# A change to a kernel

A Trainium2 kernel in raw Bass. Each change is traced through the code before it is run; then its result is given, and at the end why.

## The inputs

From the reference program:

~~~python
D_MODEL = 1024
BATCH = 1
SEQ = 512
DEPTH = 2
CTX_LEN = 256
GRID_W = 64
HEAD_DIM = 64
N_HEADS_A = (D_MODEL // 2) // HEAD_DIM
N_KV_A = N_HEADS_A // 4
GQA_GROUP = N_HEADS_A // N_KV_A
WINDOW = 128
BLOCK = 128
BAND = BLOCK + 2 * WINDOW
CONV_CH = D_MODEL // 4
CONV_W = 3
DIFF_DIM = 32
N_HEADS_C = (D_MODEL // 4) // (2 * DIFF_DIM)
N_EXPERTS = 16
EXPERT_FF = D_MODEL
CAPACITY_FACTOR = 2
ROPE_THETA = 10000.0
EPS = 1e-6
NEG_INF = -1e30
A_Q = N_HEADS_A * HEAD_DIM
A_KV = N_KV_A * HEAD_DIM
C_QK = N_HEADS_C * 2 * DIFF_DIM
C_V = N_HEADS_C * 2 * DIFF_DIM
PROJ_SPLITS = (A_Q, A_KV, A_KV, CONV_CH, CONV_CH, CONV_CH, C_QK, C_QK, C_V)
PROJ_DIM = A_Q + 2 * A_KV + 3 * CONV_CH + 2 * C_QK + C_V
MIX_DIM = A_Q + CONV_CH + C_V
kernel_name = 'hybrid_parallel_heads_ec_moe_dit'
_drawn_inputs = setup_inputs
def setup_inputs(seed: int = 0) -> dict:
    key = jax.random.key(seed)
    ks = jax.random.split(key, 20)
    D = D_MODEL
    f32 = jnp.float32
    def nrm(k, shape, s):
        return jax.random.normal(k, shape, f32) * s
    return {
        'x': nrm(ks[0], (BATCH, SEQ, D), 1.0),
        'c': nrm(ks[1], (BATCH, D), 1.0),
        'ctx': nrm(ks[2], (BATCH, CTX_LEN, D), 1.0),
        'c_ctx': nrm(ks[3], (D,), 1.0),
        'w_ada': nrm(ks[4], (DEPTH, D, 6 * D), 0.5 * D ** -0.5),
        'b_ada': nrm(ks[5], (DEPTH, 6 * D), 0.02),
        'norm1': 1.0 + nrm(ks[6], (DEPTH, D), 0.02),
        'norm2': 1.0 + nrm(ks[7], (DEPTH, D), 0.02),
        'w_in': nrm(ks[8], (DEPTH, D, PROJ_DIM), D ** -0.5),
        'w_out': nrm(ks[9], (DEPTH, MIX_DIM, D), MIX_DIM ** -0.5),
        'attn_sink': nrm(ks[10], (DEPTH, N_HEADS_A), 0.5),
        'conv_w': nrm(ks[11], (DEPTH, CONV_W, CONV_CH), CONV_W ** -0.5),
        'diff_lambda': nrm(ks[12], (DEPTH, 4, DIFF_DIM), 0.1),
        'diff_subln': 1.0 + nrm(ks[13], (DEPTH, 2 * DIFF_DIM), 0.02),
        'router': nrm(ks[14], (DEPTH, D, N_EXPERTS), D ** -0.5),
        'w_gate': nrm(ks[15], (DEPTH, N_EXPERTS, D, EXPERT_FF), D ** -0.5),
        'w_up': nrm(ks[16], (DEPTH, N_EXPERTS, D, EXPERT_FF), D ** -0.5),
        'w_down': nrm(ks[17], (DEPTH, N_EXPERTS, EXPERT_FF, D), EXPERT_FF ** -0.5),
        'norm_final': 1.0 + nrm(ks[18], (D,), 0.02),
    }
def setup_inputs(seed=0):
    import zlib
    import numpy as np
    out = dict(_drawn_inputs(seed))
    spreads = {}
    factors = {'norm1': 5.367,
     'norm2': 6.235,
     'attn_sink': 8.0,
     'diff_subln': 190.915,
     'norm_final': 23.819,
     'diff_lambda': 2.739}
    for name, (base, spread) in spreads.items():
        noise = np.random.default_rng([zlib.crc32(name.encode()), seed]).standard_normal(out[name].shape)
        drawn = base * np.exp(spread * noise) if base else spread * noise
        out[name] = __import__('jax').numpy.asarray(drawn.astype(out[name].dtype))
    for name, factor in factors.items():
        out[name] = (out[name] * factor).astype(out[name].dtype)
    return out
~~~

## The kernel

This version passes the check below. Parts that the changes do not touch are left out, as marked.

~~~python
import math
from contextlib import ExitStack
import numpy as np
import concourse.bass as bass
from concourse import mybir
F32 = mybir.dt.float32
F32R = mybir.dt.float32r
BF16 = mybir.dt.bfloat16
U32 = mybir.dt.uint32
ALU = mybir.AluOpType
ACT = mybir.ActivationFunctionType
AX_X = mybir.AxisListType.X
AX_XY = mybir.AxisListType.XY
P = 128
# ... lines 15 to 18 left out
RING = 12
SLOT = 2048
# ... lines 21 to 48 left out
def small_columns(c, c_ctx, norm1, norm2, conv_w, diff_subln, b_ada, attn_sink, diff_lambda):
    rows = [a.reshape(-1, P) for a in (c, c_ctx, norm1, norm2, conv_w, np.tile(diff_subln, (1, 2)), b_ada)]
    flat = [np.broadcast_to(a.reshape(1, -1), (P, a.size)) for a in (attn_sink, diff_lambda)]
    return np.ascontiguousarray(np.concatenate([a.T for a in rows] + flat, 1))
def build_program(nc, x, ctx, w_ada, w_adat, c_rows, w_in, w_out, router, w_gate, w_up, w_down, norm_final, small_in, rope, numbers, out):
    DEPTH, D = w_ada.shape[0], x.shape[2]
# ... lines 55 to 59 left out
    NB = NX + NC
    T = NB * P
    KD = D // P
    NE = router.shape[3]
    F = w_gate.shape[5]
    KF = F // P
    CAPX, CAPC = CAPACITY_FACTOR * SEQ // NE, CAPACITY_FACTOR * CTX // NE
    CAP = CAPX + CAPC
    HW = D // (2 * HEAD)
    NKV = HW // 4
    PAIRS = HW // 2
    HD = D // (8 * DIFF)
    NG = 2 * HD
    assert (D, F, KD, NX, NC, NE, HW, HD, PROJ) == (1024, 1024, 8, 4, 2, 16, 8, 4, 2304)
    assert (CAPX, CAPC) == (64, 32)
    UNITS_E = 12
    es = ExitStack()
    def sb(name, shape, dt=F32):
        return es.enter_context(nc.sbuf_tensor(name, shape, dt))
    def sem(name):
        return es.enter_context(nc.semaphore(name))
    res = nc.dram_tensor("residual", (T, D), F32, kind="Internal").ap()
    xnd = nc.dram_tensor("normed_rows", (T, D), F32, kind="Internal").ap()
# ... lines 83 to 89 stand in the diff
        ap = arena[:, off:off + n]
        if len(dims) == 2:
            ap = ap.rearrange("p (a b) -> p a b", a=dims[0])
        return ap
    hT = area(0, 8, T)
    convo = area(6144, 2, T)
    products = area(6144, 3 * D // 2).bitcast(BF16).rearrange("p (a k) -> p a k", a=3)
    qT = area(BIG, 4, T)
    kTd = area(BIG + 3072, 2, T)
    v_sb = area(BIG + 4608, NB, P)
    qd = [area(BIG + 5376, 2, T), ring[:, 9, 0:2 * T].rearrange("p (c m) -> p c m", c=2)]
    vd_sb = area(BIG + 6912, NB, 256)
    kd = area(BIG + 8448, 4, T // 2)
    KEY_HALVES = [(0, 1, 4), (2, 3, 5)]
    NPROB = 6
    prob = [area(BIG + 9984 + 769 * n, 769) for n in range(NPROB)]
    PT = [area(BIG + 14598, 6, P), area(BIG + 15366, 6, P)]
    PT += [ring[:, 11, 768 * n:768 * n + 768].rearrange("p (a m) -> p a m", a=6) for n in range(2)]
    dout = ring[:, 10, 0:2 * T].rearrange("p (c m) -> p c m", c=2)
    WK = BIG + 14592
    ropet = area(WK, NX, 192)
    rtmp = area(WK + 768, 512)
    rq = [area(WK + 1280 + 512 * n, 512) for n in range(2)]
    kraw = area(WK + 2304, P)
    rk = [area(WK + 2432 + 2 * P * n, 2 * P) for n in range(2)]
    kprod = area(WK + 2944, P)
    PADX, PADC = SEQ + 2, CTX + 2
    upad = area(BIG + 16134, 2, PADX + PADC)
    n_x = [area(BIG + 8448 + D * n, D) for n in range(3)]
    n_n = [area(BIG + 8448 + 3072 + D * n, D) for n in range(2)]
    n_j = area(BIG + 8448 + 5120, D)
    o_x = [area(BIG + D * n, D) for n in range(3)]
    o_n = [area(BIG + 3072 + D * n, D) for n in range(2)]
    o_h = [area(BIG + 5120 + D * n, 8, P) for n in range(2)]
    g1row = [area(BIG + 7168, D), area(BIG + 8192, D)]
    o_t = area(BIG + 9216, D)
    held = [area(8192 + D * t, D) for t in range(NX)]
    h_n = [area(BIG + 9216 - D * n, D) for n in range(2)]
    MOE1 = BIG + 5120
    onehot = area(BIG + 4608, NX * P)
# ... lines 130 to 146 stand in the diff
    masks = sb("masks", [P, 2, P], BF16)
    halves = sb("halves", [P, 2])
    dms = sb("dms", [P, 3, NB, 2, 2])
    LISTS = 80
    sel = sb("sel", [P, NE])
    eps = sb("eps", [P, 1])
    small = sb("small", [P, SMALL])
    pack = small[:, 0:62]
    bcol = small[:, 62:158].rearrange("p (l k) -> p l k", l=DEPTH)
    sinkb = small[:, 158:SMALL].rearrange("p (l h) -> p l h", l=DEPTH)
    cs = sb("cs", [P, KD, 32])
    modrow = sb("modrow", [P, 512])
    lgpart = [modrow[:, P * n:P * n + P] for n in range(2)]
    modsum = sb("modsum", [P, 4, 2])
    mod = sb("mod", [P, DEPTH, 48, 2])
    acol = sb("acol", [P, DEPTH, 2, KD, 2])
    lamr = arena[:, 0:LAMBDAS]
    lamp = sb("lamp", [P, DEPTH, 2, DIFF])
    lam2 = sb("lam2", [P, DEPTH, 2])
    nlam = sb("nlam", [P, DEPTH])
    sublc = sb("sublc", [P, DEPTH])
    stat = sb("stat", [P, 3, NB])
    smx = sb("smx", [P, 3, 8])
# ... lines 170 to 195 left out
    where = {}
    def plan(key, srcs):
        where[key] = len(units)
# ... lines 199 to 202 left out
        order = [0, 1, 2, 6, 7, 8, 3, 5, 4]
# ... lines 204 to 214 left out
    for l in range(DEPTH):
# ... lines 216 to 221 left out
        turn = RING + len(EXTRA[l])
        plan(("exp", l), [None for m in range(UNITS_E * NE) if m % turn < RING])
    ada_stream = [u for lg in ADA_REST for u in ada_units(*lg)]
    ada_free = sem("ada_free")
    ada_landed = [sem(f"ada_landed{s}") for s in range(ADA_SLOTS)]
    long_sum = sem("long_sum")
    long_landed = [sem(f"long_landed{s}") for s in range(LONG_SLOTS)]
    s_crow = sem("c_rows_loaded")
    s_crs = sem("c_rows_silu")
    s_crd = sem("silu_row_stored")
    s_mod = sem("mod_complete")
    free = sem("ring_free")
    landed = [sem(f"ring_landed{s}") for s in range(RING)]
    extra_landed = [sem(f"extra_landed{s}") for s in range(EARLY[1] + len(LATE))]
    TURN = [RING + len(x) for x in EXTRA]
    def long_place(l, m):
        turn, u = divmod(m, TURN[l])
        if u < RING:
            n = where[("exp", l)] + u
            return ring[:, n % RING, :], landed[n % RING], 16 * (n // RING + 1 + turn)
        x = u - RING
        at = EXTRA[l][x]
        if l == 0:
# ... lines 245 to 250 stand in the diff
    def slot(n, k):
        return ring[:, n % RING, :].rearrange("p (k m) -> p k m", k=k)
    def long_slot(l, j):
        return ring[:, (where[("wout", l)] + j) % RING, :].rearrange("p (a k) -> p a k", a=2)
    def c_row(l, s):
        return long_slot(l, LONG_SLOTS)[:, s, :]
    def long_streams(l):
        return 2 if l < DEPTH - 1 else 1
    def long_summed(l, units):
        return long_sum, sum(LONG_CHUNKS * long_streams(j) for j in range(l)) + 2 * units * long_streams(l)
    LONG_A = [(0, 0, 3, 4, 4, 5, 8, 7), (0, 2, 2, 3, 3, 3, 4, 4)]
    LONG_D = [(7, 7, 7, 6, 6, 0, 0), (3, 3, 3, 2, 0, 0, 0)]
    for l in range(DEPTH):
        assert sum(LONG_A[l]) + sum(LONG_D[l]) == LONG_CHUNKS * long_streams(l)
    def arrive(e, n):
        e.wait_ge(landed[n % RING], 16 * (n // RING + 1))
    s_const = sem("const_made")
    s_cload = sem("const_loaded")
    s_rout = sem("router_loaded")
    s_lamr = sem("lambdas_loaded")
    s_cs = sem("silu_ready")
    s_row = sem("ada_row")
    s_adaT = sem("ada_transposed")
# ... lines 274 to 280 left out
    s_nf = sem("final_gain_loaded")
# ... lines 282 to 300 left out
    def nq(l):
        return NB if l < DEPTH - 1 else NX
# ... lines 303 to 369 left out
    def signals(l):
# ... lines 371 to 374 left out
        s |= dict.fromkeys("qe qde x1 ort orc oxn ot od oa lp lc lg".split(), n)
        s |= dict.fromkeys("S nm exp".split(), 16 * n)
# ... lines 377 to 384 left out
        s |= dict.fromkeys("xt xm xs gc silu he th hs yg".split(), NE)
# ... lines 386 to 394 left out
        s |= {f"stn{j}": 16 * len(range(j, n, 2)) for j in range(2)}
# ... lines 396 to 405 left out
    LS = [Layer(l) for l in range(DEPTH)]
# ... lines 407 to 412 left out
    def lam_init(l):
        return 0.8 - 0.6 * math.exp(-0.3 * l)
# ... lines 415 to 420 left out
    def rows_landed(l, t):
        if l and t < 3:
            return lead_in[t], 16 * l
        return LS[l](f"nx{t % 3}", 16 * (t // 3 + (l == 0)))
    def done_a(l, t):
        return LS[l]("pa", t + 1) if t < NB - 1 else (free, spent(where[("winA", l)]) + 3)
    def done_b(l, t):
        return LS[l]("pb", t + 1) if t < NB - 1 else (free, spent(where[("winD", l)]) + 3)
    def conv_done(l, j, part):
        if part == "main":
            if l < DEPTH - 1:
                return LS[l]("cm", j + 1)
            if j % 2 == 0:
                return LS[l]("cm", j // 2 + 1)
        elif j % 2 == 0:
            return LS[l]("cx", j // 2 + 1)
        return free, spent(where[("winC", l, j // 2)]) + 1
    def done_o(l, t):
        return LS[l]("po", t + 1) if t < nq(l) - 1 else (free, spent(where[("wout", l)]) + 4)
    GATE0, UP, GATE, DOWN, DOWN_LAST = 0, 4, 8, 12, 8
    PAIR_LOOPS = (NE - 2) // 2
    def unit_no(l, e, m):
        return e * UNITS_E + (spent(where[("exp", l)]) + m)
# ... lines 444 to 457 left out
    def _(sp):
        def load(n):
            if n >= RING:
                sp.wait_ge(free, spent(n) - RING + 1)
            src, k = units[n]
            sp.dma_start(slot(n, k), src).then_inc(landed[n % RING], 16)
        def load_long_ada(l, u):
            if u >= LONG_SLOTS:
                sp.wait_ge(*long_summed(l, u - LONG_SLOTS + 1))
            sp.dma_start(long_slot(l, u % LONG_SLOTS), w_adat[l, u]).then_inc(long_landed[u % LONG_SLOTS], 16)
        n = 0
        sp.dma_start(small[:], small_in[:, 0:SMALL]).then_inc(s_cload, 16)
        for l in range(DEPTH):
            base = where[("exp", l)]
            while n < base:
                if l and n == where[("winA", l)] + 3:
                    sp.wait_ge(*LS[l - 1]("sc", 16 * NE))
                    sp.wait_ge(*LS[l - 1]("sk", 16 * NE))
                    for j in range(3):
                        sp.dma_start(n_x[j], res[toks(j), :]).then_inc(lead_in[j], 16)
                    for j in range(3):
                        sp.wait_ge(*rows_landed(l, j))
                if n == where[("winD", l)]:
                    sp.wait_ge(free, spent(where[("wout", l)] + LONG_SLOTS) - RING + 1)
                    if l == 0:
                        sp.dma_start(long_slot(l, LONG_SLOTS),
                                     c_rows.rearrange("(a s) k -> a s k", a=1).broadcast_to([P, 2, D])).then_inc(s_crow, 16)
                    else:
                        sp.wait_ge(s_crd, 16)
                        sp.dma_start(c_row(l, 0), silu_row.broadcast_to([P, D])).then_inc(s_crow, 16)
                    for u in range(LONG_SLOTS):
                        load_long_ada(l, u)
                if n == where[("wout", l)]:
                    for u in range(LONG_SLOTS, LONG_UNITS):
                        load_long_ada(l, u)
                    sp.wait_ge(*long_summed(l, LONG_UNITS))
                    if l == 0:
                        sp.wait_ge(s_crd, 16)
                        sp.wait_ge(ada_free, len(ada_stream))
                if l == DEPTH - 1 and n == where[("wout", l)] + 3:
                    sp.wait_ge(*LS[l]("S", 8 * nq(l)))
                load(n)
                n += 1
            wv = [w[l] for w in (w_gate, w_up, w_down)]
            sp.wait_ge(*LS[l]("AV", 6 * nq(l)))
            sp.wait_ge(*LS[l]("dnorm", 2 * nq(l)))
            def load_long(which, expert, m0):
                for q in range(4):
                    m = m0 + q
                    dst, sem_of, _ = long_place(l, m)
                    if m < RING:
                        sp.wait_ge(free, spent(base) + m + 1 - RING)
                    elif m >= TURN[l]:
                        sp.wait_ge(free, spent(base) + m + 1 - TURN[l])
                    if m == RING + EARLY[l]:
                        sp.wait_ge(free, spent(where[("wout", l)]) + 4)
                        if l < DEPTH - 1:
                            sp.wait_ge(*LS[l]("ot", nq(l)))
                            for j in range(3):
                                sp.wait_ge(*LS[l](f"stx{j}", 16 * len(range(j, nq(l), 3))))
                            for j in range(2):
                                sp.wait_ge(*LS[l](f"stn{j}", 16 * len(range(j, nq(l), 2))))
                    sp.dma_start(dst.rearrange("p (k n) -> p k n", k=2), wv[which][expert, q]).then_inc(sem_of, 16)
            m = 0
            for e in range(NE):
                for which, expert in ([(0, 0)] if e == 0 else []) + [(1, e)] + (
                        [(0, e + 1)] if e < NE - 1 else []) + [(2, e)]:
                    load_long(which, expert, m)
# ... lines 526 to 531 stand in the diff
        sp.wait_ge(s_end, 16 * NX)
    @block.gpsimd
    def _(pool):
        pool.memset(ident[:], 0.0)
        pool.memset(identb[:], 0.0)
        pool.memset(masks[:], 0.0)
        pool.memset(sel[:], 0.0)
        pool.memset(eps[:], EPS)
        pool.memset(cs[:], 0.0)
        pool.memset(vpad[:], 0.0)
        pool.memset(rout[:], 0.0)
        pool.memset(perch[:], 0.0)
        pool.memset(afft[:], -1.0)
        plink(pool, pool.memset(ipad[:], 0.0))
        for t in (ident, identb):
            pool.affine_select(out=t[:], in_=t[:], compare_op=ALU.not_equal, fill=1.0, base=0,
                               pattern=[[-1, P]], channel_multiplier=1)
        pool.affine_select(out=masks[:, 0, :], in_=masks[:, 0, :], compare_op=ALU.is_ge, fill=MASKED, base=0,
                           pattern=[[1, P]], channel_multiplier=-1)
        pool.affine_select(out=masks[:, 1, :], in_=masks[:, 1, :], compare_op=ALU.is_ge, fill=MASKED, base=0,
                           pattern=[[-1, P]], channel_multiplier=1)
        plink(pool, pool.affine_select(out=sel[:], in_=sel[:], compare_op=ALU.not_equal, fill=1.0, base=0,
                                       pattern=[[-1, NE]], channel_multiplier=1))
        plink(pool, pool.affine_select(out=sel[:], in_=sel[:], compare_op=ALU.not_equal, fill=1.0, base=-32,
# ... lines 556 to 560 left out
        for l in range(DEPTH):
            L = LS[l]
# ... lines 563 to 566 left out
            if l:
                pool.wait_ge(*LS[l - 1]("sc", 16 * NE))
                pool.wait_ge(*LS[l - 1]("sk", 16 * NE))
# ... lines 570 to 576 left out
            if l == 0:
                pool.wait_ge(s_crs, 1)
                pool.dma_start(silu_row, c_row(0, 0)[0:1, :]).then_inc(s_crd, 16)
                for m, (src, k) in enumerate(ada_stream):
                    if m < ADA_SLOTS:
                        pool.wait_ge(free, ADA_SLOT + ADA_STRIDE * m + 1)
# ... lines 583 to 589 left out
                    p0 = prob[u % NPROB][:, 0:st.keys]
                    pool.tensor_scalar(p0, p0, smx[:, 2, u % 8:u % 8 + 1], None, ALU.mult).then_inc(L["first"], 1)
            tq = nq(l) * P
            pool.wait_ge(*L("mix", 2 * nq(l)))
            pool.tensor_tensor(sqd[:, :, 0:tq], dout[:, :, 0:tq], dout[:, :, 0:tq], ALU.mult).then_inc(L["dsq"], 1)
            pool.wait_ge(*L("AV", 6 * nq(l)))
            for t in range(3):
                pool.dma_start(row_x(l, t), rows(t)).then_inc(L[f"ox{t % 3}"], 16)
            if l == DEPTH - 1:
                pool.wait_ge(*L("ox0", 16))
                pool.dma_start(row_x(l, 3), rows(3)).then_inc(L["ox0"], 16)
            for t in range(nq(l)):
                if l < DEPTH - 1:
                    pool.wait_ge(*L("x1", t + 1))
                    pool.dma_start(res[toks(t), :], o_x[t % 3]).then_inc(L[f"stx{t % 3}"], 16)
                pool.wait_ge(*L("oxn", t + 1))
                pool.dma_start(xnd[toks(t), :], row_n(l, t)).then_inc(L[f"stn{t % 2}"], 16)
                if l < DEPTH - 1 and t + 3 < nq(l):
                    pool.wait_ge(*L(f"stx{t % 3}", 16 * (t // 3 + 1)))
                    pool.dma_start(o_x[t % 3], rows(t + 3)).then_inc(L[f"ox{t % 3}"], 16)
            for j in range(3 if l < DEPTH - 1 else 0):
                pool.wait_ge(*L(f"stx{j}", 16 * len(range(j, nq(l), 3))))
            for j in range(2):
# ... lines 613 to 621 stand in the diff
            plink(pool, pool.tensor_copy(gidx[0:CAPX, :], iT[0:CAPX, 0:1]))
            halves_of = res.rearrange("t (h n) -> (t h) n", h=2)
            quarters_of = res.rearrange("t (j n) -> (t j) n", j=4)
            def gather():
                pool.indirect_dma_start(out=xg[l][0:n_tok, :], out_offset=None, in_=xnd,
                                        in_offset=bass.IndirectOffsetOnAxis(ap=gidx[0:n_tok, 0:1], axis=0)
                                        ).then_inc(L["gat"], 16)
            if l < DEPTH - 1:
                pool.indirect_dma_start(out=xg[l][0:CAPX, :], out_offset=None, in_=xnd,
                                        in_offset=bass.IndirectOffsetOnAxis(ap=gidx[0:CAPX, 0:1], axis=0)
                                        ).then_inc(L["gl"], 16)
                pool.wait_ge(*L("ri", 2))
                pool.indirect_dma_start(out=xg[l][CAPX:CAP, :], out_offset=None, in_=xnd,
                                        in_offset=bass.IndirectOffsetOnAxis(ap=cidx[:, 0:1], axis=0)
                                        ).then_inc(L["gat"], 16)
                pool.wait_ge(*L("gl", 16))
            else:
                gather()
            pool.wait_ge(*L("gat", 16))
            pool.wait_ge(*L("xt", 1))
            plink(pool, pool.tensor_copy(gidx[0:n_tok, :], iT[0:n_tok, 1:2]))
            gather()
            if l == DEPTH - 1:
# ... lines 645 to 655 left out
            def add_latent():
                pool.indirect_dma_start(out=halves_of,
                                        out_offset=bass.IndirectOffsetOnAxis(ap=sidx[:, 0:1], axis=0),
                                        in_=yg[l][:, 0:512], in_offset=None, compute_op=ALU.add
                                        ).then_inc(L["sc"], 16)
            def add_context():
                pool.indirect_dma_start(out=quarters_of,
                                        out_offset=bass.IndirectOffsetOnAxis(ap=sidx[:, 1:2], axis=0),
                                        in_=yg[l][:, 512:768], in_offset=None, compute_op=ALU.add
# ... lines 665 to 667 left out
            with pool.Fori(0, NE - 2) as e:
# ... lines 669 to 674 left out
                pool.wait_ge(*L("yg", e + 1))
# ... lines 676 to 687 left out
            for e in (NE - 2, NE - 1):
                plink(pool, pool.tensor_copy(sidx[:], jT[:, :, e]))
                pool.wait_ge(*L("yg", e + 1))
# ... lines 691 to 697 left out
    def _(act):
# ... lines 699 to 707 left out
        for l in range(DEPTH):
            L = LS[l]
# ... lines 710 to 716 left out
            for i in range(NB + 2):
# ... lines 718 to 730 left out
                if 1 <= i <= NB:
# ... lines 732 to 740 left out
                    else:
                        act.activation(rk[t % 2].rearrange("p (g two d) -> p g two d", g=NKV, two=2),
                                       bank(kb, P).rearrange("p (g d) -> p g d", g=NKV).unsqueeze(2)
                                       .broadcast_to([P, NKV, 2, HEAD]), ACT.Copy)
# ... lines 745 to 775 left out
            def exponent(st, x):
# ... lines 777 to 783 left out
                act.activation(p, scored(st, x), ACT.Exp,
                               bias=smx[:, 0, u % 8:u % 8 + 1], accum_out=smx[:, 1, u % 8:u % 8 + 1]
                               ).then_inc(L["exp"], 1)
# ... lines 787 to 809 left out
            for t in range(nq(l)):
                s = stream(t)
                act.wait_ge(*L("x1", t + 1))
                if t >= 2:
                    act.wait_ge(*L("ot", t - 1))
                    act.wait_ge(*L(f"stn{t % 2}", 16 * (t // 2)))
                alink(act, act.activation(row_n(l, t), row_x(l, t), ACT.Square, accum_out=stat[:, 0, t:t + 1]))
                act.activation(stat[:, 1, t:t + 1], stat[:, 0, t:t + 1], ACT.Sqrt, bias=eps[:], scale=1.0 / D
                               ).then_inc(L["ort"], 1)
                act.wait_ge(*L("orc", t + 1))
                act.activation(row_n(l, t), row_x(l, t), ACT.Copy, scale=stat[:, 2, t:t + 1]).then_inc(L["oxn"], 1)
                if t == NX:
                    act.wait_ge(*L("asub", 1))
                    act.activation(aff[:, 0:NX, :], aff[:, 0:NX, :], ACT.Exp).then_inc(L["aexp"], 1)
                act.wait_ge(*L("ot", t + 1))
                if t >= 2:
                    act.wait_ge(*L("lg", t - 1))
                for k in range(4, 8):
                    ins = act.activation(o_h[t % 2][:, k, :], bank(5, P, (k - 4) * P), ACT.Identity,
                                         bias=mod[:, l, 24 + k, s:s + 1], scale=acol[:, l, 1, k, s:s + 1])
                ins.then_inc(L["oa"], 1)
                act.wait_ge(*L("lp", t + 1))
                if t >= 2:
                    act.wait_ge(*L("lg", t - 1))
                act.activation(lgpart[t % 2], bank(7, P, P * (t % 2)), ACT.Copy).then_inc(L["lc"], 1)
            b0, b1 = list_groups(l)[-1][0:2]
            act.wait_ge(*L("asub", len(list_groups(l))))
            act.activation(aff[:, b0:b1, :], aff[:, b0:b1, :], ACT.Exp).then_inc(L["aexp"], 1)
            act.wait_ge(*L("gx", 2 if l == DEPTH - 1 else 3))
# ... lines 839 to 844 stand in the diff
                act.wait_ge(free, units_done)
                act.activation(sg[l][:, 0:n_col], psum[:, 1024:1024 + n_col], ACT.Silu).then_inc(L["silu"], 1)
            for e, _ in body_experts(act):
                silu(e, unit_no(l, e, UP) if isinstance(e, int) and e == 0
                     else unit_no(l, e, GATE + 4 - UNITS_E))
            silu(NE - 1, unit_no(l, NE - 1, GATE + 4 - UNITS_E))
            act.activation(rootx[:], eps[:], ACT.Sqrt)
        for t in range(NX):
            act.wait_ge(f_sum, t + 1)
            alink(act, act.activation(spare[t % 2], held[t], ACT.Square, accum_out=stat[:, 0, t:t + 1]))
            act.activation(stat[:, 1, t:t + 1], stat[:, 0, t:t + 1], ACT.Sqrt, bias=eps[:], scale=1.0 / D
                           ).then_inc(f_rms, 1)
    @block.tensor
    def _(pe):
        mm, tr = pe.matmul, pe.transpose
        pe.wait_ge(s_const, 1)
        pe.wait_ge(s_cs, 1)
        def ada_mm(gi, at=0):
            l, g = ada_order[gi]
            if gi:
                pe.wait_ge(s_row, gi)
            for h in range(2):
                m = 2 * (gi - 4) + h
                if gi < 4:
                    n = where[("ada", l, g)] + h
# ... lines 870 to 876 left out
                ins.then_inc(free if gi < 4 else ada_free, 1)
# ... lines 878 to 884 left out
        def turn_block(l, t):
            pe.wait_ge(*LS[l]("xn", t + 1))
            for k in range(KD):
                ins = tr(bank(k // 4, P, (k % 4) * P), n_n[t % 2][:, k * P:(k + 1) * P], ident[:])
            ins.then_inc(LS[l]["nt"], 1)
# ... lines 890 to 894 left out
        for l in range(DEPTH):
            L = LS[l]
            last = l == DEPTH - 1
            for i in range(NB + 2):
# ... lines 899 to 905 left out
                if 1 <= i <= NB:
# ... lines 907 to 912 left out
                    for j in range(3):
                        if last and t >= NX and j < 2:
                            continue
                        if t == 0:
                            arrive(pe, where[("winA", l)] + j)
                        dst = bank(2 + t % 2, 256, 256 * j) if j < 2 else bank(4 + t % 2, 256)
                        for k in range(KD):
                            ins = mm(dst, hT[:, k, toks(t)], slot(where[("winA", l)] + j, 8)[:, k, :], start=k == 0,
                                     stop=k == KD - 1)
                        if t == (NX if last and j < 2 else NB) - 1:
                            ins.then_inc(free, 1)
# ... lines 924 to 939 left out
            for i in range(NB + 1):
                if i < NB:
# ... lines 942 to 947 left out
                    for j in range(3):
# ... lines 949 to 955 left out
                        if t == 0:
                            arrive(pe, where[("winD", l)] + j)
                        dst = bank(2 + t % 2, 256, 256 * j) if j < 2 else bank(4 + t % 2, 256)
                        for k in range(KD):
                            ins = mm(dst, hT[:, k, toks(t)], slot(where[("winD", l)] + j, 8)[:, k, :], start=k == 0,
                                     stop=k == KD - 1)
                        if t == (NX if last and j < 1 else NB) - 1:
                            ins.then_inc(free, 1)
# ... lines 964 to 981 left out
            def scores(st):
                if st.i:
                    pe.wait_ge(*L("exp", 2 * st.i))
# ... lines 985 to 1020 left out
            def beside(i):
                j, part, ks = conv_piece(l, i)
                if part:
# ... lines 1024 to 1026 left out
                    if cc == 0 and part == "main" and ks[0] == 0:
                        arrive(pe, where[("winC", l, tile)])
                    t0, n = (0, SEQ) if part == "main" else (SEQ, CTX)
                    for k in ks:
                        ins = mm(bank(6, n), slot(where[("winC", l, tile)], 8)[:, k, cc * P:(cc + 1) * P],
                                 hT[:, k, t0:t0 + n], start=k == 0, stop=k == KD - 1)
                    if ends(ks):
                        if cc and part == ("main" if last else "ctx"):
                            ins.then_inc(free, 1)
# ... lines 1036 to 1049 left out
            def values(st):
# ... lines 1051 to 1060 left out
                if gain_chunk(l, st):
                    t, cc = gain_chunk(l, st)
                    pe.wait_ge(*L("dsr", 1))
                    for h in range(2):
                        mm(psum[64 * h:64 * h + 64, a0 + P:a0 + 2 * P],
                           dms[:, 2, t, cc, h:h + 1].broadcast_to([P, HEAD]), ident[:], start=True, stop=True)
# ... lines 1067 to 1092 left out
            for r in range(1 if last else 2):
                for k in range(KD):
                    ins = mm(bank(4 + 2 * r, P, k * P), mod[:, l, 16 + k, r:r + 1].broadcast_to([P, P]), ident[:],
                             start=True, stop=True)
                ins.then_inc(L["gx"], 1)
            def second_gates():
                pe.wait_ge(*L("x1", nq(l) - 1))
                for k in range(KD):
                    r0, c0 = 64 * (k // 4), (k % 4) * P
                    ins = mm(psum[r0:r0 + CAPX, c0:c0 + P], mod[:, l, 40 + k, 0:1].broadcast_to([P, CAPX]),
                             ident[:], start=True, stop=True)
                if not last:
                    for k in range(KD):
                        r0, c0 = 32 * (k // 2), 512 + (k % 2) * P
                        ins = mm(psum[r0:r0 + CAPC, c0:c0 + P], mod[:, l, 40 + k, 1:2].broadcast_to([P, CAPC]),
                                 ident[:], start=True, stop=True)
                ins.then_inc(L["gx"], 1)
            wo = where[("wout", l)]
# ... lines 1111 to 1113 left out
            def mixed_rows(t, ks):
                for k in ks:
# ... lines 1116 to 1120 left out
                    if t == nq(l) - 1 and k % 2 == 1:
                        ins.then_inc(free, 1)
# ... lines 1123 to 1163 left out
            for i in range(nq(l) + 1):
                if i < nq(l):
                    if i >= 2:
                        pe.wait_ge(*L("x1", i - 1))
# ... lines 1168 to 1196 left out
            def product(e, m0, b, lhs, lhs_c, between=None):
                for q in range(4):
                    if q == 2 and between:
                        between(e)
                    weights, sem_of, value = long_place(l, UNITS_E * e + m0 + q)
# ... lines 1202 to 1218 left out
                    ins.then_inc(free, 1)
            def turn_gated(e):
                pe.wait_ge(*L("he", e + 1))
                for f in range(4 if last else 6):
                    ins = tr(bank(0, P, f * P), hrow[l][:, f * P:(f + 1) * P], ident[:])
# ... lines 1224 to 1232 left out
            def part_of_first(m0, b, latents, at_last=None):
                for q in range(4):
                    if q == 3 and at_last:
                        at_last()
                    weights, sem_of, value = long_place(l, m0 + q)
# ... lines 1238 to 1249 left out
                    if not latents:
                        ins.then_inc(free, 1)
# ... lines 1252 to 1261 left out
            else:
# ... lines 1263 to 1266 left out
                pe.wait_ge(*L("x1", nq(l)))
# ... lines 1268 to 1275 left out
            def to_tokens(e, part):
                pe.wait_ge(*L("yg", e + 1))
                if part == 0 or e < NE - 1:
                    pe.wait_ge(*L("ad", 2 * e + part))
                for blk in (2 * part, 2 * part + 1):
                    for h in range(2):
                        half = slice(64 * h, 64 * h + 64)
                        ins = mm(bank(sums_at(part, blk, h, e)), onehot[half, blk * P:(blk + 1) * P], yg[l][half, 0:512],
# ... lines 1284 to 1309 left out
    def _(dve):
# ... lines 1311 to 1331 left out
        def ada_row(gi, b=0):
# ... lines 1333 to 1335 left out
            if gi < 4:
                dve.wait_ge(free, where[("ada", l, g)] + 2)
# ... lines 1338 to 1340 left out
        def ada_col(gi, b=1):
# ... lines 1342 to 1345 left out
            tt(mod[:, l, 4 * g:4 * g + 4, :], modsum[:],
               bcol[:, l, 4 * g:4 * g + 4].unsqueeze(2).broadcast_to([P, 4, 2]), ALU.add).then_inc(s_col, 1)
# ... lines 1348 to 1350 left out
        def norm_scales(l, which, n):
            c0, n0 = (8, 32)[which], 16 + 16 * which + 8 * l
            stt(acol[:, l, which, :, 0:n], mod[:, l, c0:c0 + 8, 0:n], 1.0,
                pack[:, n0:n0 + 8].unsqueeze(2).broadcast_to([P, 8, n]), ALU.add, ALU.mult).then_inc(s_norm[which], 1)
        def long_sums(l, first, count):
# ... lines 1356 to 1368 left out
            if count and first + count == LONG_CHUNKS * n:
                dve.wait_ge(*long_summed(l, LONG_UNITS))
                m = mod[:, l, LONG_CHUNK:, 0:n]
                tt(m, m, bcol[:, l, LONG_CHUNK:].unsqueeze(2).broadcast_to([P, LONG_CHUNKS, n]), ALU.add).then_inc(s_mod, 1)
                dve.wait_ge(s_mod, l + 1)
                norm_scales(l, 1, n)
        def normed(l, t):
            L = LS[l]
# ... lines 1377 to 1387 left out
        def swap_sin(src, n, dim, tab, tmp):
# ... lines 1389 to 1393 left out
            for w in range(2):
                tt(t4[:, :, :, w, :], s4[:, :, :, 1 - w, :],
                   S4[:, :, w, :].unsqueeze(1).broadcast_to([P, n, 2, h]), ALU.mult)
            return tab[:, 0:dim]
        for l in range(DEPTH):
            L = LS[l]
# ... lines 1400 to 1402 left out
            for i in range(NB + 2):
# ... lines 1404 to 1412 left out
                if 1 <= i <= NB and i - 1 < NX:
# ... lines 1414 to 1421 left out
                    dlink(dve, tt(rq[t % 2].rearrange("p (h d) -> p h d", d=HEAD),
                                  bank(2 + t % 2).rearrange("p (h d) -> p h d", d=HEAD),
                                  C.unsqueeze(1).broadcast_to([P, HW, HEAD]), ALU.mult))
# ... lines 1425 to 1429 left out
                    dlink(dve, tt(k_out, k_in, C.unsqueeze(1).broadcast_to([P, NKV, HEAD]), ALU.mult))
                    twice = [P, NKV, 2, HEAD]
                    tt(rk[t % 2].rearrange("p (g two d) -> p g two d", g=NKV, two=2),
                       k_out.unsqueeze(2).broadcast_to(twice),
                       rtmp[:, 0:P].rearrange("p (g d) -> p g d", d=HEAD).unsqueeze(2).broadcast_to(twice), ALU.add
# ... lines 1435 to 1441 left out
            for i in range(NB + 1):
# ... lines 1443 to 1445 left out
                if i < NX:
# ... lines 1447 to 1454 left out
                    dlink(dve, tt(rq[t % 2].rearrange("p (g d) -> p g d", d=DIFF),
                                  bank(2 + t % 2).rearrange("p (g d) -> p g d", d=DIFF),
                                  C.unsqueeze(1).broadcast_to([P, 16, DIFF]), ALU.mult))
# ... lines 1458 to 1488 left out
                dve.tensor_copy((dout[:, st.n // 2, :] if st.kind == "D" else mixc(st.n))[:, toks(st.b)],
                                psum[:, a0:a0 + P]).then_inc(L["mix"], 1)
# ... lines 1491 to 1512 left out
            for i in range(len(steps) + 4):
# ... lines 1514 to 1521 left out
                if 1 <= i <= len(steps):
# ... lines 1523 to 1525 left out
                    dve.wait_ge(*L("exp", 2 * st.i + 2))
# ... lines 1527 to 1549 left out
                dve.wait_ge(*L("gx", r + 1))
                dve.tensor_copy(g1row[r], bank(4 + 2 * r, D)).then_inc(L["gxe"], 1)
            def per_block(col, b0, b1):
                return affm[:, col, b0:b1].unsqueeze(2).broadcast_to([P, b1 - b0, NE])
            def shifted(g):
                b0, b1 = list_groups(l)[g][0:2]
                lgt = bank(6, (b1 - b0) * NE, b0 * NE).rearrange("p (b e) -> p b e", e=NE)
                dve.wait_ge(*L("lg", b1))
                dlink(dve, dve.tensor_reduce(affm[:, 0, b0:b1], lgt, axis=AX_X, op=ALU.max))
                tt(aff[:, b0:b1, :], lgt, per_block(0, b0, b1), ALU.subtract).then_inc(L["asub"], 1)
            def affinities(g):
                b0, b1 = list_groups(l)[g][0:2]
                dve.wait_ge(*L("aexp", g + 1))
                dlink(dve, dve.tensor_reduce(affm[:, 0, b0:b1], aff[:, b0:b1, :], axis=AX_X, op=ALU.add))
                dlink(dve, dve.reciprocal(affm[:, 1, b0:b1], affm[:, 0, b0:b1]))
                for b in range(b0, b1, 2):
                    ins = tt(afft[:, :, 16 * b:16 * b + NE], aff[:, b:b + 2, :],
                             affm[:, 1, b:b + 2].unsqueeze(2).broadcast_to([P, 2, NE]), ALU.mult)
                ins.then_inc(L["aff"], 1)
            def list_rows(g):
                rows = list_groups(l)[g][2]
                return slice(rows[0], rows[-1] + NE)
            def lists_in(g):
# ... lines 1573 to 1579 stand in the diff
                    dve.wait_ge(*L("li", 1))
                else:
                    dlink(dve, ins)
            def best_eight(g, r):
                rows = list_rows(g)
                wk = work[l][rows, 0:2 * P]
                v8, i8 = vals[rows, 8 * r:8 * r + 8], idx[rows, 8 * r:8 * r + 8]
                dlink(dve, dve.max(v8, wk))
                dlink(dve, dve.max_index(i8, v8, wk))
                if 8 * r + 8 < list_groups(l)[g][3]:
                    dlink(dve, dve.match_replace(wk, v8, wk, -1.0))
            def copies(ap, n):
                return ap.unsqueeze(1).broadcast_to([NE, P // n, n])
            def slots_out(g):
                for pad, lists in ((vpad, vals), (ipad, idx)):
                    if g == 0:
                        dve.tensor_copy(pad[0:NE, :].rearrange("p (h c) -> p h c", h=2), copies(lists[0:NE, :], CAPX))
                        ins = ts(pad[32:48, :].rearrange("p (h c) -> p h c", h=2), copies(lists[32:48, ::-1], CAPX),
                                 float(2 * P) if pad is ipad else 0.0, None, ALU.add)
                    else:
                        ins = dve.tensor_copy(pad[64:80, :].rearrange("p (h c) -> p h c", h=4),
                                              copies(lists[64:80, 0:CAPC], CAPC))
                ins.then_inc(L["pad"], 1)
# ... lines 1603 to 1624 left out
            for t in range(nq(l)):
# ... lines 1626 to 1628 left out
                if last and t >= 2:
                    dve.wait_ge(*L("ot", t - 1))
                    dve.wait_ge(*L(f"stn{t % 2}", 16 * (t // 2)))
                part = row_n(l, t) if last else o_t
                dlink(dve, tt(part, bank(2 * (t % 2), D), g1row[s], ALU.mult))
                tt(row_x(l, t), row_x(l, t), part, ALU.add).then_inc(L["x1"], 1)
# ... lines 1635 to 1671 left out
            def rows_in(e, par):
                dve.wait_ge(*L("xt", e + 1))
                for s, a, b in parts:
                    ins = tt(xs[l][par][:, :, a:b], turned[:, :, a:b],
                             acol[:, l, 1, :, s:s + 1].broadcast_to([P, 8, b - a]), ALU.mult)
                ins.then_inc(L["xm"], 1)
                dve.wait_ge(*L("xm", e + 1))
                for s, a, b in parts:
                    ins = tt(xs[l][par][:, :, a:b], xs[l][par][:, :, a:b],
                             mod[:, l, 24:32, s:s + 1].broadcast_to([P, 8, b - a]), ALU.add)
                ins.then_inc(L["xs"], 1)
            def gated(e, units_done):
                if last and isinstance(e, int) and e == 0:
                    dve.wait_ge(*L("stn1", 16 * len(range(1, nq(l), 2))))
                dve.wait_ge(free, units_done)
                dve.wait_ge(*L("silu", e + 1))
                tt(hrow[l][:, 0:n_col], psum[:, 2048:2048 + n_col], sg[l][:, 0:n_col], ALU.mult).then_inc(L["he"], 1)
# ... lines 1689 to 1692 left out
            def rows_out(e, units_done):
# ... lines 1694 to 1704 left out
                dve.wait_ge(free, units_done)
                if isinstance(e, int) and e == 0:
                    dve.wait_ge(*L("g2e", 1))
                if last:
                    tt(yg[l][:, 0:512], bank(6), g2row[l][:, 0:512], ALU.mult).then_inc(L["yg"], 1)
                    return
                stt(yg[l][:, 0:512], bank(6), gcur[:, 0:1], g2row[l][:, 0:512], ALU.mult, ALU.mult)
                stt(yg[l][:, 512:768], bank(7, 256), gcur[:, 1:2], g2row[l][:, 512:768], ALU.mult, ALU.mult
                    ).then_inc(L["yg"], 1)
# ... lines 1714 to 1720 left out
            def first_latents():
                c0 = xs[l][0][:, :, 0:CAPX]
                dve.wait_ge(*L("xtl", 1))
                dlink(dve, tt(c0, turned[:, :, 0:CAPX], acol[:, l, 1, :, 0:1].broadcast_to([P, 8, CAPX]), ALU.mult))
                tt(c0, c0, mod[:, l, 24:32, 0:1].broadcast_to([P, 8, CAPX]), ALU.add).then_inc(L["xsl"], 1)
            def first_context():
                c1 = xs[l][0][:, :, CAPX:CAP]
                dve.wait_ge(*L("xt", 1))
                tt(c1, turned[:, :, CAPX:CAP], acol[:, l, 1, :, 1:2].broadcast_to([P, 8, CAPC]), ALU.mult
                   ).then_inc(L["xm"], 1)
                dve.wait_ge(*L("xm", 1))
                tt(c1, c1, mod[:, l, 24:32, 1:2].broadcast_to([P, 8, CAPC]), ALU.add).then_inc(L["xs"], 1)
# ... lines 1733 to 1746 left out
            for e, par in body_experts(dve):
                first_one = isinstance(e, int) and e == 0
                if not first_one:
                    rows_out(e - 1, unit_no(l, e, DOWN + 4 - UNITS_E))
# ... lines 1751 to 1758 left out
            rows_out(e - 1, unit_no(l, e, DOWN + 4 - UNITS_E))
# ... lines 1760 to 1765 left out
            dve.wait_ge(*L("yg", e))
            rows_out(e, unit_no(l, e, DOWN_LAST + 4))
        def final_sum(t):
            e = NE - 1
            if t % 2 == 0:
                dve.wait_ge(*LS[-1]("sa", 2 * e + t // 2 + 2))
            for h in range(2):
                half = held[t][:, 512 * h:512 * h + 512]
                ins = tt(half, half, bank(sums_at(t // 2, t, h, e)), ALU.add)
            ins.then_inc(f_sum, 1)
        dve.wait_ge(s_nf, 16)
        dve.wait_ge(*LS[-1]("ad", 2 * (NE - 1)))
        final_sum(0)
        for t in range(NX):
            if t + 1 < NX:
                final_sum(t + 1)
            dve.wait_ge(f_rms, t + 1)
            dlink(dve, dve.reciprocal(stat[:, 2, t:t + 1], stat[:, 1, t:t + 1]))
            dve.wait_ge(f_sum, t + 1)
            stt(held[t], held[t], stat[:, 2, t:t + 1], fgain, ALU.mult, ALU.mult).then_inc(f_out, 1)
    es.close()
_INS = ["x", "ctx", "w_ada", "w_adat", "c_rows", "w_in", "w_out", "router", "w_gate", "w_up", "w_down", "norm_final"]
_SMALL = ["c", "c_ctx", "norm1", "norm2", "conv_w", "diff_subln", "b_ada", "attn_sink", "diff_lambda"]
HEAD_COLUMNS = 2048
def by_feature(w):
    d, k, n = w.shape
    return np.ascontiguousarray(w.reshape(d, k, n // (2 * P), 2, P).transpose(0, 2, 4, 3, 1))
# ... lines 1793 to 1799 stand in the diff
    arrays = {f"in_{n}": np.ascontiguousarray(inputs[n]) for n in _INS}
    for n in ("w_gate", "w_up", "w_down", "w_out"):
        arrays[f"in_{n}"] = by_partition(inputs[n], 2)
    arrays["in_w_ada"] = by_partition(inputs["w_ada"], 4, 512)
    arrays["in_w_adat"] = by_feature(inputs["w_adat"])
    arrays["in_w_in"] = by_partition(inputs["w_in"], 8, 256)[:, :, 0]
    arrays["in_router"] = np.ascontiguousarray(
        inputs["router"].reshape(inputs["router"].shape[0], -1, P, inputs["router"].shape[2]).transpose(2, 0, 1, 3))
    arrays["small_columns"] = small_columns(*(np.asarray(inputs[n]) for n in _SMALL))
    shape = inputs["x"].shape
    arrays["rope_table"] = rope_tables(shape[1])
    arrays["token_numbers"] = np.arange(shape[1], dtype=np.float32)[None, :]
    args = [nc.dram_tensor(n, a.shape, mybir.dt.from_np(a.dtype), kind="ExternalInput").ap()
            for n, a in arrays.items()]
    args.append(nc.dram_tensor("out_y", shape, F32, kind="ExternalOutput").ap())
    build_program(nc, *args)
    r = run_bass_kernel_spmd(nc, [arrays], core_ids=[0])
    return r.results[0]["out_y"]
~~~

## The check

Each version is built for the chip and then run in the instruction-level simulator with its race detector on. The run must end, and the outputs must be finite and agree with the reference within bounds. A version can fail by a data race, a semaphore race, a deadlock, NaN or inf, wrong values, a read of memory that it has not written, or a refusal by the build. The simulator fills memory that was never written with NaN and refuses most reads of bytes that still belong to an earlier tile. The race detector takes semaphore waits and drains, with what follows from them, as order. Queue order serves between TensorE's matmuls and transposes, except in the row-tile case below; on another engine it does not order a compute instruction's write after an earlier compute instruction's read, whatever the distance. It also counts as data races, when nothing orders them, two engines on one PSUM bank and 32-partition quadrant, reads included; two matmuls from different row tiles of one tiling mode into one bank and quadrant; and two Pool instructions in which different Q7 cores both read or both write the same 16 partitions, the cores being counted from each operand's start partition. A wait on an engine's compute instruction covers its earlier compute instructions. Most reads of SBUF or PSUM bytes last written under another tensor's name are refused, padding included.

## Change 1, to the kernel above

~~~diff
--- before.py
+++ after.py
@@ -83,7 +83,7 @@
     silu_row = nc.dram_tensor("silu_row", (1, D), F32, kind="Internal").ap()
     ring = sb("ring", [P, RING, SLOT])
     arena_at = nc.sbuf_base
-    arena = sb("arena", [P, 25360])
+    arena = sb("arena", [P, 25360 + SLOT])
     BIG = 7680
     def area(off, *dims):
         n = int(np.prod(dims))
@@ -130,17 +130,16 @@
     spare = [area(MOE1 + 1536, D), area(MOE1, D)]
     xg = [area(BIG + 10240, D), area(MOE1 + 1536, D)]
     sg = [area(BIG + 12032, F), area(MOE1 + 2560, 512)]
-    hrow = [area(BIG + 13056, F), area(MOE1 + 3072, 512)]
-    yg = [area(BIG + 14080, D), area(MOE1 + 3584, 512)]
-    work = [area(BIG + 16128, 2 * P), area(MOE1 + 4096, 2 * P)]
-    g2row = [area(BIG + 16640, D), area(MOE1 + 4352, 512)]
-    fgain = area(BIG + 16384, D)
+    hrow = [area(BIG + 13056, F), sg[1]]
+    yg = [area(BIG + 14080, D), area(MOE1 + 3072, 512)]
+    work = [area(BIG + 16128, 2 * P), area(MOE1 + 3584, 2 * P)]
+    g2row = [area(BIG + 16640, D), area(MOE1 + 3840, 512)]
     sqd = area(BIG + 8448, 2, T)
     xs = [[area(BIG + 5120 + 8 * CAP * n, 8, CAP) for n in range(2)], [area(MOE1 + 8 * CAPX * n, 8, CAPX) for n in range(2)]]
     hTs = [area(BIG + 5120 + 16 * CAP, 6, P), area(MOE1 + 16 * CAPX, 4, P)]
     LATE = [SLOT * n for n in range(6)]
-    EXTRA = [LATE, [BIG + 10240, BIG + 12288, BIG + 14336] + LATE[0:4]]
-    EARLY = [0, 3]
+    EXTRA = [LATE, [BIG + 11536 + SLOT * n for n in range(4)] + LATE[0:4] + [BIG + 9488]]
+    EARLY = [0, 4]
     assert DEPTH == 2
     ident = sb("ident", [P, P])
     identb = sb("identb", [P, P], BF16)
@@ -245,6 +244,8 @@
             return arena[:, at:at + SLOT], extra_landed[EARLY[1] + x], 16 * (turn + 1)
         loads = len(range(RING + x - EARLY[1], UNITS_E * NE, TURN[0])) if x >= EARLY[1] else 0
         return arena[:, at:at + SLOT], extra_landed[x], 16 * (turn + 1 + loads)
+    FGAIN_UNIT = UNITS_E * (NE - 2) + 8
+    fgain = long_place(DEPTH - 1, FGAIN_UNIT)[0][:, 0:D]
     def spent(n):
         beside = UNITS_E * NE - len(range(where[("exp", 0)], where[("winA", 1)]))
         return n + beside * (n >= where[("winA", 1)])
@@ -526,6 +527,8 @@
                     m += 4
             if l < DEPTH - 1:
                 n = where[("winA", l + 1)]
+        sp.wait_ge(free, spent(where[("exp", DEPTH - 1)]) + FGAIN_UNIT + 1)
+        sp.dma_start(fgain, norm_final.rearrange("(a n) -> a n", a=1).broadcast_to([P, D])).then_inc(s_nf, 16)
         for t in range(NX):
             sp.wait_ge(f_out, t + 1)
             sp.dma_start(out[0, toks(t), :], held[t]).then_inc(s_end, 16)
@@ -613,9 +616,6 @@
                 pool.wait_ge(*L(f"stn{j}", 16 * len(range(j, nq(l), 2))))
             n_tok = CAP if l < DEPTH - 1 else CAPX
             if l == DEPTH - 1:
-                pool.wait_ge(*L("x1", nq(l)))
-                pool.dma_start(fgain, norm_final.rearrange("(a n) -> a n", a=1).broadcast_to([P, D])
-                               ).then_inc(s_nf, 16)
                 pool.wait_ge(*L("lg", nq(l)))
                 pool.dma_start(modrow[:], numbers.broadcast_to([P, SEQ])).then_inc(s_num, 16)
             pool.wait_ge(*L("ri", 1))
@@ -839,6 +839,7 @@
             n_col = 512 if l == DEPTH - 1 else 768
             if l == DEPTH - 1:
                 act.wait_ge(*L("stn0", 16 * len(range(0, nq(l), 2))))
+                act.wait_ge(*L("stn1", 16 * len(range(1, nq(l), 2))))
             act.activation(g2row[l][:, 0:n_col], psum[:, 0:n_col], ACT.Copy).then_inc(L["g2e"], 1)
             n_col = 512 if l == DEPTH - 1 else 768
             def silu(e, units_done):
@@ -1573,7 +1574,7 @@
                 rows = list_rows(g)
                 dve.wait_ge(*L("aT", g + 1))
                 if last:
-                    dve.wait_ge(*L("stn0", 16 * len(range(0, nq(l), 2))))
+                    dve.wait_ge(*L("stn1", 16 * len(range(1, nq(l), 2))))
                 ins = dve.tensor_copy(work[l][rows, 0:2 * P], psum[rows, LISTS_AT:LISTS_AT + 2 * P])
                 if g == 0:
                     ins.then_inc(L["li"], 1)
@@ -1793,7 +1794,7 @@
 def kernel(**inputs):
     import concourse.bacc as bacc
     from concourse.bass_utils import run_bass_kernel_spmd
-    nc = bacc.Bacc("TRN2", target_bir_lowering=False, num_devices=1)
+    nc = bacc.Bacc("TRN2", target_bir_lowering=False, num_devices=1, dynamic_dma_scratch_size=8192)
     ada = np.asarray(inputs["w_ada"])
     inputs = dict(inputs, w_ada=ada[:, :, 0:HEAD_COLUMNS], w_adat=ada[:, :, HEAD_COLUMNS:],
                   c_rows=np.concatenate([np.asarray(inputs["c"]), np.asarray(inputs["c_ctx"])[None, :]], 0))
~~~

### Trace

1. The hunks in order.
 - `arena` grows by SLOT to 27408 words per partition.
 - In layer 1, `hrow[1]` becomes `sg[1]`, and `yg[1]`, `work[1]` and `g2row[1]` move down. `fgain` leaves the arena.
 - `EXTRA[1]` becomes four early places, `LATE[0:4]` and `BIG + 9488`. `EARLY[1]` goes from 3 to 4.
 - `fgain` is now the ring place of layer 1 unit 176.
 - SP loads it after a wait on `free`, and Pool's load with its `x1` wait goes.
 - ACT waits for `stn1` as well before `g2row`.
 - DVE waits for `stn1` instead of `stn0` before `work`.
 - The DMA scratch is set to 8192.

2. Space. The arena takes 2048 x 4 = 8192 more bytes per partition. The Trainium skill's SBUF page gives the usual descriptor scratch as 16 KiB, so 8192 gives back 8 KiB. The net change is zero, and the total cannot be formed because tensors are left out.

3. Addresses, with BIG = 7680 and MOE1 = 12800.
 - `xs[1]` is 12800..13824, `hTs[1]` 13824..14336, `xg[1]` 14336..15360 and `sg[1]` 15360..15872.
 - `yg[1]` is 15872..16384, `work[1]` 16384..16640 and `g2row[1]` 16640..17152.
 - `h_n[1]` is 15872..16896 and `h_n[0]` is 16896..17920.
 - `held` is 8192..12288.
 - The extras are 19216, 21264, 23312, 25360 (ending at 27408), then 0..8192, then 17168..19216.
 - Among the MoE buffers and extras nothing overlaps except the intended `hrow`/`sg`, since 17152 is below 17168.

4. Does `work[1]` wait for the right store? It lies inside `h_n[1]`, whose stores are those of odd t. `stn1` to 16 x 2 = 32 covers t = 1 and 3. `g2row[1]` straddles both `h_n` buffers, and ACT now waits for `stn0` and `stn1`. `yg[1]` is in `h_n[1]` and is written after `g2e`, which follows that wait. These moves agree with the new addresses.

5. Is `hrow[1] = sg[1]` safe? `gated` runs `tt(hrow..., psum..., sg..., ALU.mult)` with identical in and out patterns, both fp32 SBUF and element for element. The next `silu` writes `sg` after `free` reaches the end of its gate units. Safety then depends on where `turn_gated(e - 1)` stands in the PE order, and the body loop is left out. That cannot be decided here, so nothing is charged to it.

6. `fgain`: FGAIN_UNIT = 12 x 14 + 8 = 176. TURN[1] = 12 + 9 = 21, and divmod(176, 21) = (8, 8), so u = 8 and it is a ring slot. The slot's next use would be unit 8 + 9 x 21 = 197, past the last unit 191. SP waits for `free` at base + 177, so the product has read the weights. DVE waits `s_nf` 16 before using it, and the name `ring` is the same for writer and reader. This closes.

7. Semaphores of the extras: `extra_landed` has 4 + 6 = 10 entries, and layer 1 uses 0..8. For x = 8 the layer 0 loads are range(16, 192, 18), which gives 10, so the value is 16 x (turn + 1 + 10). It is the same semaphore that layer 0 uses for LATE[4], so the count matches.

8. Early places, m = 12..15, words 19216..27408. The place at 23312..25360 covers both channels of `upad` (23814..25358). Units m up to 11 wait `free` up to `spent(base)`, and `done_o` shows that by `spent(wout) + 4` the last output product is done. That product consumes the mixed rows, conv included, so the `upad` reads lie before it. `prob` and `PT` are covered by the `AV` and `dnorm` waits.

9. m = 16..19 go to 0..8192 behind the wait at `m == RING + EARLY[l]` = 16, `free` at `spent(wout) + 4`. `held` starts at 8192, so these are clear.

10. m = 20: u = 20, x = 8, place 17168..19216. Which waits does `load_long` make? `m < RING` is false, `m >= TURN[l]` is 20 >= 21 and false, and `m == 16` is false. SP therefore issues it straight after m = 19, ordered only behind `free` at `spent(wout) + 4`, `AV` and `dnorm`. The `ot`, `stx` and `stn` waits at m = 16 stand under `if l < DEPTH - 1` and are skipped in layer 1.

11. Who uses 17168..17920 at that time? It is the upper 752 words of `h_n[0]`. The body of `row_n` is left out, but `h_n` has exactly the two-deep form, and the old waits (`stn0` before `work` at 16896) and the new ones match `row_n(1, t) = h_n[t % 2]`. For t = 2, DVE writes `part = row_n(l, 2)`, ACT writes it by Square and by the scaled Copy (`oxn` = 3), PE transposes it, and Pool stores it to `xnd`, incrementing `stn0` to 32.

12. Does `free` = `spent(wout) + 4` come after these? The last increment is in `mixed_rows` at t = nq - 1 = 3. Before that row, at i = 3, PE waits `x1` >= 2, which covers t = 0 and 1 only. Could a left-out PE line wait for `ot` of t = 2? Even then, Pool's store DMA of row 2 is not known complete by that; `stn0` 32 shows it. The printed waits on that value are ACT's before `g2row`, which follows its row loop through t = 3 and so `x1` = 4, itself needing the last mixed row. So the store's read is not ordered before the increment.

13. Timing for the middle trip: PE finishes mixed row 3 and raises `free` while, unless a left-out PE line orders it, ACT may still be scaling row 2 and Pool has yet to store it. SP's 1 MiB load of unit 20 writes the same words. A late store would carry expert weights into `xnd`. The previous first extra began at BIG + 10240 = 17920, exactly past `h_n[0]`; the new one begins 752 words inside it.

14. Later trips of that place (m = 41, 62) wait `free` at base + m - 20, long after the stores.

15. Weighing: the unit 20 load against the `h_n[0]` accesses of t = 2 is an unordered write on words both touch, whatever the schedule. Wrong values could follow, but the detector meets the race first. The in-place `hrow` stays undecided and weaker. A data race is expected.

Verdict before the run: it fails with a data race (chance of passing: 6 in 100).

### Result

The version failed with a data race.

~~~text
RaceCondition: Single-core race (core 0)
WRITE(arena) without proper synchronization with prior op READ(arena) that updates stn0 to 80, but this WRITE only waited on stn0 >= 64. Both are SDMA packets (numbered per (queue, engine) ring, over the whole run, in the order their producers registered them): prior is packets on SWDGE queue 0 (qPoolDynamic) engines 0,1,2,3,4,5,6,7,8,9,10,11,12,13,14,15 (#93 on engine 0); current is packets on HWDGE queue of SP (qSPDynamicHW) engines 0,1,2,3,4,5,6,7,8,9,10,11,12,13,14,15 (#284 on engine 0): different DMA queues, and nothing but a waited semaphore orders packets across queues. Remedy: wait the [cut]
Prior Instruction I-1278 :  PL DMACopy wait:S[oxn]>=9 out=[dt.float32@normed_rows_set+262144:[[1024, 128], [1, 1024]]] in=[dt.float32@arena_set+16896:[[27408, 128], [1, 1024]]] queue=qPoolDynamic mode=Copy oob_is_err=True cce_op=AluOpType.bypass single_packet=False ant_dge_precooked=False  update:S[stn0]+=16
Current Instruction I-609 :  SP DMACopy out=[dt.float32@arena_set+17168:[[27408, 128], [1, 2048]]] in=[dt.float32@in_w_gate_set+18874368:[[2048, 128], [1, 2048]]] queue=qSPDynamicHW mode=Copy oob_is_err=True cce_op=AluOpType.bypass single_packet=False ant_dge_precooked=True  update:S[extra_landed8]+=16
~~~

## Trying a fix

Steps 10 to 13 found it: I-609 is unit 20's load at 17168, I-1278 row 2's store from 16896, wanting stn0 at 48 + 32 = 80, not 64. Unit 20 needs that wait, and one on `ot` is put beside it for PE's transposes of row 2; units 16 to 19 need neither.

~~~diff
--- before.py
+++ after.py
@@ -519,4 +519,7 @@
                             for j in range(2):
                                 sp.wait_ge(*LS[l](f"stn{j}", 16 * len(range(j, nq(l), 2))))
+                    if l == DEPTH - 1 and m == TURN[l] - 1:
+                        sp.wait_ge(*LS[l]("ot", nq(l)))
+                        sp.wait_ge(*LS[l]("stn0", 16 * len(range(0, nq(l), 2))))
                     sp.dma_start(dst.rearrange("p (k n) -> p k n", k=2), wv[which][expert, q]).then_inc(sem_of, 16)
             m = 0
~~~

TURN[1] - 1 is 20, so SP waits once, with stn0 at 48 + 32 = 80 and all four rows of layer 1 transposed. Those rows need only weights loaded earlier, so a deadlock is unlikely. No space or count changes. What remains is a fault hidden behind the first: `hrow[1]` in `sg[1]`, whose order rests on left-out PE lines, and the halved DMA scratch. Chance of passing: 83 in 100.

The patched version passed the check.

The pass confirms the cure, with the overlap and the whole change kept, though the patched version was not run on a chip. The `ot` wait is one row wider than needed: a count of 3 covers row 2, and `nq(l)` asks for 4. Something has to order those transposes, since a wait on `stn0` alone does not cover PE's reads. PE's lines around them are left out, so whether `free` at `spent(wout) + 4` already orders them, and with that whether the `ot` wait is needed at all, cannot be read here. No run tested either wait alone, and no other place in `EXTRA[1]` meets `h_n`.

## Why change 1 failed

The deciding rule is the message's: nothing but a waited semaphore orders packets across queues. The Trainium skill's DMA page agrees that the completion semaphore is the ordering a kernel author has. Before the change layer 1's first extra began at 17920, just past `h_n[0]`, so no load there needed a row-store wait. A chip is exposed too: a late store could put expert weights in `normed_rows`, which the gathers read. That was not run.

The trace in hindsight. The forecast before the run was right. Steps 10 to 12 decided it. One statement in step 12 is too narrow: ACT's is not the only printed wait on `stn0` at 32 in the layer, since Pool's own loop over `stn{j}` after the row stores waits for it too. Neither wait stands before SP's load of unit 20, so the conclusion holds. Step 13's "middle trip" is the first trip of that place. Its last sentence miscounts: the place at 17168 begins 272 words inside `h_n[0]` and covers the last 752, as step 11 has it, and it is the last entry of `EXTRA[1]`, while the new first extra begins at 19216.

Step 11 inferred `row_n` from the form of `h_n`; the store's source in the message confirms it for row 2. Step 13's ACT that "may still be scaling row 2" rests partly on left-out PE lines, and the message names only the store.

Step 5 left `hrow[1] = sg[1]` open. The patched version keeps it and passes, as it keeps the other moves, the new place of `fgain` and the smaller scratch; no run tested any of these alone.

To carry over. When a DMA prefetch place is moved or added in a reused arena, intersect its range with every staging buffer, and for the first unit sent there check which wait covers each earlier access to those words, the completion of a store and an engine's reads alike. Do not count a wait that a layer condition skips.
